# A change to a kernel

A Trainium2 kernel in Tile for eight cores. Each change is traced through the code before it is run; then its result is given, and at the end why.

## The inputs

From the reference program:

~~~python
D_MODEL = 1024
BATCH = 1
SEQ = 1024
DEPTH = 1
CHUNK = 64
Q_BLOCK = 128
PLE_DIM = 256
DEEPNORM_ALPHA = (2 * DEPTH) ** 0.25
DEEPNORM_BETA = (8 * DEPTH) ** -0.25
LN_EPS = 1e-5
RMS_EPS = 1e-6
MIX_WIDTH = D_MODEL
HEAD_DIM = 64
POOL_WIDTH = MIX_WIDTH // 4
POOL_GROUPS = 4
POOL_GROUP_DIM = POOL_WIDTH // POOL_GROUPS
POOL_WINDOWS = (2, 4, 8, 16)
SSD_WIDTH = 3 * MIX_WIDTH // 8
SSD_HEADS = SSD_WIDTH // HEAD_DIM
SSD_GROUPS = 2
SSD_STATE = 128
SSD_CONV = 4
SSD_XBC_WIDTH = SSD_WIDTH + 2 * SSD_GROUPS * SSD_STATE
SB_WIDTH = MIX_WIDTH - POOL_WIDTH - SSD_WIDTH
SB_HEADS = SB_WIDTH // HEAD_DIM
COL_POOL = 0
COL_Z = COL_POOL + POOL_WIDTH
COL_XBC = COL_Z + SSD_WIDTH
COL_DT = COL_XBC + SSD_XBC_WIDTH
COL_Q = COL_DT + SSD_HEADS
COL_K = COL_Q + SB_WIDTH
COL_V = COL_K + SB_WIDTH
IN_COLS = COL_V + SB_WIDTH
D_FF = ((8 * D_MODEL // 3 + 255) // 256) * 256
FFN_CONV = 3
kernel_name = 'hybrid_pool_ssd_stickbreak_deepnorm_trunk'
~~~

The reference program's inputs, by name, type and shape, before any split over the cores:

~~~text
x: bfloat16 [1, 1024, 1024]
p: bfloat16 [1, 1, 1024, 256]
w_in: bfloat16 [1, 1024, 2694]
pool_w: bfloat16 [1, 4, 64, 64]
pool_scale: bfloat16 [1, 256]
ssd_conv_w: bfloat16 [1, 4, 896]
ssd_conv_b: bfloat16 [1, 896]
ssd_dt_bias: bfloat16 [1, 6]
ssd_a_log: bfloat16 [1, 6]
ssd_d: bfloat16 [1, 6]
ssd_norm_w: bfloat16 [1, 384]
w_out: bfloat16 [1, 1024, 1024]
ln1_g: bfloat16 [1, 1024]
ln1_b: bfloat16 [1, 1024]
ffn_w_up: bfloat16 [1, 1024, 5632]
ffn_conv_w: bfloat16 [1, 3, 5632]
ffn_conv_b: bfloat16 [1, 5632]
ffn_w_down: bfloat16 [1, 2816, 1024]
ln2_g: bfloat16 [1, 1024]
ln2_b: bfloat16 [1, 1024]
ple_w_gate: bfloat16 [1, 1024, 1024]
ple_w_proj: bfloat16 [1, 256, 1024]
~~~

## The kernel

This version passes the check below. Parts that the changes do not touch are left out, as marked.

~~~python
from contextlib import ExitStack
import concourse.bass as bass
import concourse.tile as tile
from concourse import mybir
from concourse.libnrt import CoreAddress, get_dma_mask_from_physical, logical_to_physical_core_id
BF = mybir.dt.bfloat16
F32 = mybir.dt.float32
ACT = mybir.ActivationFunctionType
OP = mybir.AluOpType
GROUPS = [list(range(8))]
ALPHA = 2.0 ** 0.25
NEG = -1.0e30
DEP = mybir.DependencyInfo(mybir.DependencyClass.Sync, mybir.DependencyReason.DATA)
_DUMP = ()
def input_shard_spec():
    return {}
def kernel(tc, ins, outs):
    nc = tc.nc
    es = ExitStack()
    ds = bass.ds
    pid_s = nc.sync.partition_id()
    pid_v = nc.vector.partition_id()
    pid_a = nc.scalar.partition_id()
    cst = es.enter_context(tc.sbuf_pool(name="cst", bufs=1))
    wts = es.enter_context(tc.sbuf_pool(name="wts", bufs=1))
    dmp = [0]
    def dump(name, ap, parts=128):
# ... lines 28 to 32 left out
        t = cst.tile([128, 1024], BF, name="dump")
        nc.vector.memset(t[:], 0.0)
        dst = t[0:parts, 0:n]
# ... lines 36 to 41 left out
        dmp[0] += 1
    def exchange(out_ap, in_ap, repeat=None, rearrange=None, stream=None):
        with tc.collective(replica_groups=GROUPS, shared_outs=[out_ap], sems=1, stream=stream) as cc:
            inc = cc.remote_dma_broadcast_einops(
                out_ap, in_ap, remote_sem=cc.sems[0], repeat=repeat, rearrange=rearrange)
            cc.wait_inc(cc.sems[0], inc, acquire=[out_ap])
    def after(inst, *earlier):
        for e in earlier:
            tc.add_manual_dep(inst.ins, e.ins.name, DEP, reason="load order")
    pre = []
    def load(out, in_, *gates, depth=4):
        d = nc.sync.dma_start(out=out, in_=in_)
        after(d, *gates)
        if len(pre) >= depth:
            after(d, pre[-depth])
        pre.append(d)
        return d
    x = ins["x"][0]
    win = ins["w_in"][0].rearrange("(k p) c -> p k c", p=128)
    xkv = cst.tile([128, 1024], BF, name="xkv")
    xtok = cst.tile([128, 1024], BF, name="xtok")
    xhal = cst.tile([32, 1024], BF, name="xhal")
    ms = ExitStack()
    ET = mybir.EngineType
# ... lines 66 to 70 left out
    wxa = wip.tile([128, 8, 512], BF, name="wxa")
    wxb = wip.tile([128, 8, 384], BF, name="wxb")
    wdt = wip.tile([128, 8, 6], BF, name="wdt")
    wk = wip.tile([128, 8, 384], BF, name="wk")
    wv = wip.tile([128, 8, 384], BF, name="wv")
    wq = wip.tile([128, 8, 384], BF, name="wq")
    wp = wip.tile([128, 8, 256], BF, name="wp")
    dg = wip.tile([128, 28, 128], BF, name="dg", tag="dgz")
    prmc = cst.tile([28, 128], BF, name="prmc")
    prm = cst.tile([21, 128], BF, name="prm")
    cbr = mxp.tile([128, 896], BF, name="cbr")
    nc.vector.memset(cbr[:], 0.0)
    hp = cst.tile([128, 3, 6], BF, name="hp")
    pwb = cst.tile([128, 2, 128], BF, name="pwb")
    rows = lambda h: h[:].flatten().rearrange("(t p) -> t p", p=128)
    mhalf = cst.tile([128, 2], F32, name="mhalf")
    nc.vector.memset(mhalf[:], -0.5)
    warm = cst.tile([128, 2], F32, name="warm")
    nc.scalar.activation(warm[:], mhalf[:], ACT.Softplus)
    nc.scalar.dma_start(out=xhal[0:16, :], in_=x[ds((pid_a * 64 + 1008) % 1024, 16), :])
    nc.scalar.dma_start(out=xhal[16:32, :], in_=x[ds(pid_a * 64 + 496, 16), :])
    nc.scalar.dma_start(out=prmc[:], in_=rows(ins["ssd_conv_w"]))
    for i, n in enumerate(("ssd_dt_bias", "ssd_a_log")):
        nc.scalar.dma_start(out=hp[:, i, :], in_=ins[n][0].partition_broadcast(128))
    nc.scalar.dma_start(out=cbr[0:1, :], in_=ins["ssd_conv_b"][0:1, :])
    nc.scalar.dma_start(out=wdt[:], in_=win[:, :, 1536:1542])
    nc.sync.dma_start(out=wxa[:, 0:4, :], in_=win[:, 0:4, 640:1152])
# ... lines 98 to 105 left out
    nc.sync.dma_start(out=wp[:], in_=win[:, :, 0:256])
    nc.sync.dma_start(out=hp[:, 2, :], in_=ins["ssd_d"][0].partition_broadcast(128))
    nc.sync.dma_start(out=prm[0:2, :], in_=rows(ins["pool_scale"]))
    nc.sync.dma_start(out=prm[2:5, :], in_=rows(ins["ssd_norm_w"]))
    nc.sync.dma_start(out=prm[5:13, :], in_=rows(ins["ln1_g"]))
    nc.sync.dma_start(out=prm[13:21, :], in_=rows(ins["ln1_b"]))
    wrm = mxp.tile([128, 512], BF, name="wrm")
    nc.vector.memset(wrm[:], 0.0)
    ident = cst.tile([128, 128], BF, name="ident")
    nc.gpsimd.memset(ident[:], 1.0)
    nc.gpsimd.affine_select(out=ident[:], in_=ident[:], compare_op=OP.is_equal, fill=0.0,
                            base=0, pattern=[[-1, 128]], channel_multiplier=1)
    nones = cst.tile([128, 128], BF, name="nones")
    nc.vector.memset(nones[:], -1.0)
    ones = cst.tile([128, 128], F32, name="ones")
    nc.vector.memset(ones[:], 1.0)
    ahi = 1.1875
    al = cst.tile([128, 2, 128], BF, name="al")
    for i, v in enumerate((ahi, ALPHA - ahi)):
        nc.gpsimd.tensor_scalar(al[:, i, :], ident[:], v, None, OP.mult)
    idh = cst.tile([128, 128], BF, name="idh")
    nc.gpsimd.tensor_scalar(idh[:], ident[:], 0.5, None, OP.mult)
    hrow = cst.tile([128, 128], BF, name="hrow")
    nc.vector.memset(hrow[:], 0.5)
    blk = cst.tile([128, 2], F32, name="blk")
# ... lines 131 to 133 left out
    nzt = cst.tile([128, 8], F32, name="nzt")
    nc.vector.memset(nzt[:], 1.0)
    nc.vector.memset(nzt[:, 0:1], 0.0)
    nz = cst.tile([128, 1], F32, name="nz")
    nc.vector.tensor_copy(nz[:], nzt[:, ds(pid_v, 1)])
    iz = cst.tile([128, 1], F32, name="iz")
    nc.vector.tensor_scalar(iz[:], nz[:], -1.0, 1.0, OP.mult, OP.add)
    qz = mxp.tile([128, 3, 2, 128], BF, name="qz")
    nc.vector.memset(qz[0:64, :, 1, :], 0.0)
    nc.vector.memset(qz[64:128, :, 0, :], 0.0)
    hsend = mxp.tile([128, 8, 2, 48], BF, name="hsend")
    nc.vector.memset(hsend[:, 0, 0, :], 0.0)
    acc3 = mxp.tile([128, 768], BF, name="acc3")
    accv = acc3[:].rearrange("p (h c) -> p h c", c=128)
    nc.vector.memset(accv[:, :, 0:64], 0.0)
    m1 = cst.tile([128, 128], F32, name="m1")
    nc.gpsimd.affine_select(out=m1[:], in_=ones[:], compare_op=OP.is_gt, fill=0.0,
                            base=0, pattern=[[-1, 128]], channel_multiplier=1)
    nc.gpsimd.memset(m1[64:128, 0:64], 0.0)
    m2 = cst.tile([128, 128], F32, name="m2")
    nc.gpsimd.affine_select(out=m2[:], in_=ones[:], compare_op=OP.is_ge, fill=0.0,
                            base=0, pattern=[[1, 128]], channel_multiplier=-1)
    nc.gpsimd.memset(m2[0:64, 64:128], 0.0)
    ngm = cst.tile([128, 128], BF, name="ngm")
    nc.gpsimd.memset(ngm[:], 0.0)
    nc.gpsimd.affine_select(out=ngm[:], in_=ngm[:], compare_op=OP.is_ge, fill=NEG,
                            base=0, pattern=[[1, 128]], channel_multiplier=-1)
    nc.gpsimd.memset(ngm[0:64, 64:128], NEG)
    wtab = cst.tile([128, 896], BF, name="wtab")
    nc.gpsimd.memset(wtab[:], 0.0)
    nc.gpsimd.affine_select(out=wtab[:], in_=wtab[:], compare_op=OP.is_gt, fill=NEG,
                            base=-384, pattern=[[1, 896]], channel_multiplier=-1)
    ntri = cst.tile([128, 128], BF, name="ntri")
    nc.gpsimd.memset(ntri[:], -1.0)
    nc.gpsimd.affine_select(out=ntri[:], in_=ntri[:], compare_op=OP.is_ge, fill=0.0,
                            base=0, pattern=[[-1, 128]], channel_multiplier=1)
    cnt = cst.tile([128, 2, 64], F32, name="cnt")
    nc.gpsimd.iota(cnt[:], pattern=[[0, 2], [1, 64]], base=1, channel_multiplier=0,
                   allow_small_or_imprecise_dtypes=True)
    nc.gpsimd.memset(pwb[:], 0.0)
    for g in range(4):
        o = 64 * (g % 2)
        nc.sync.dma_start(out=pwb[o:o + 64, g // 2, o:o + 64], in_=ins["pool_w"][0, g])
    psu = es.enter_context(tc.psum_pool(name="psu", bufs=2))
    psm = es.enter_context(tc.psum_pool(name="psm", bufs=3))
    pso = es.enter_context(tc.psum_pool(name="pso", bufs=1))
    def pt(shape, dt=F32, name="m"):
        return psm.tile(shape, dt, name=name, tag="m")
    def spin(n):
        w = psu.tile([128, 512], F32, name="spin", tag="u")
        for i in range(n):
            nc.tensor.matmul(w[:], lhsT=wrm[:, 0:128], rhs=wrm[:], start=True, stop=True)
    spin(8)
    xT = mxp.tile([128, 8, 2, 80], BF, name="xT")
    pab = [pt([128, 4, 2, 64], BF) for i in range(2)]
    for k in range(8):
        nc.tensor.transpose(pab[k // 4][:, k % 4, :, :].rearrange("p b t -> p (b t)"), xtok[:, k * 128:(k + 1) * 128], ident[:])
    p1 = pt([128, 8, 32], BF)
    for k in range(8):
        nc.tensor.transpose(p1[:, k, :], xhal[:, k * 128:(k + 1) * 128], ident[0:32, 0:32])
    xTm = mxp.tile([128, 8, 128], BF, name="xTm")
# ... lines 195 to 203 left out
    pcc = cst.tile([128, 28], F32, name="pcc")
    nc.vector.tensor_copy(pcc[:], pcv[:])
    dg = wip.tile([128, 28, 128], BF, name="dg", tag="dgz")
# ... lines 207 to 216 left out
    u = mxp.tile([128, 7, 2, 67], BF, name="u")
# ... lines 218 to 227 left out
    xkT = mxp.tile([128, 8, 128], BF, name="xkT")
    pxk = [psu.tile([128, 4, 128], BF, name="pxk", tag="u") for i in range(2)]
# ... lines 230 to 236 left out
    dtr = mxp.tile([128, 6], F32, name="dtr")
    nc.vector.tensor_add(dtr[:], pdt[:], hp[:, 0, :])
    dt = mxp.tile([128, 6], F32, name="dt")
    nc.scalar.activation(dt[:], dtr[:], ACT.Softplus)
    ea_log = mxp.tile([128, 6], F32, name="ea_log")
    nc.scalar.activation(ea_log[:], hp[:, 1, :], ACT.Exp)
    adt = mxp.tile([128, 6], F32, name="adt")
    nc.vector.scalar_tensor_tensor(adt[:], dt[:], -1.0, ea_log[:], OP.mult, OP.mult)
    adt2 = mxp.tile([128, 2, 6], F32, name="adt2")
    for b in range(2):
        nc.vector.tensor_scalar(adt2[:, b, :], adt[:], blk[:, b:b + 1], None, OP.mult)
    adtM = mxp.tile([128, 6, 128], F32, name="adtM", tag="adtM")
    nc.gpsimd.tensor_tensor(adtM[:], m2[:].unsqueeze(1).to_broadcast([128, 6, 128]),
                            adt[:].unsqueeze(2).to_broadcast([128, 6, 128]), OP.mult)
    kvE = mxp.tile([128, 8, 768], BF, name="kvE")
    srecv = mxp.tile([128, 8, 108], F32, name="srecv")
    hprev = mxp.tile([128, 8, 2, 48], BF, name="hprev")
    ce = ExitStack()
    cc = ce.enter_context(tc.collective(replica_groups=GROUPS, shared_outs=[kvE[:], srecv[:], hprev[:]], sems=3))
    def send(i, out_ap, in_ap, **kw):
        inc = cc.remote_dma_broadcast_einops(out_ap, in_ap, remote_sem=cc.sems[i], **kw)
        cc.wait_inc(cc.sems[i], inc, acquire=[out_ap])
    kvs = mxp.tile([128, 768], BF, name="kvs")
    pk = pt([128, 3, 128])
# ... lines 261 to 265 left out
    cmask = cst.tile([128, 4, 64], BF, name="cmask")
    for j in range(4):
        nc.vector.tensor_copy(cmask[:, j, :], wtab[:, ds(pid_v * 64 + (384 - 128 * j), 64)])
    inv = cst.tile([128, 2, 2, 64], F32, name="inv")
    for t in range(2):
        for hf in range(2):
# ... lines 272 to 275 left out
    icnt = cst.tile([128, 2, 64], F32, name="icnt")
# ... lines 277 to 289 left out
    dec = mxp.tile([128, 4, 6], F32, name="dec")
    nc.scalar.activation(dec[:], pdd[:], ACT.Exp)
    tot = dec[:, 2:4, :]
    E6 = mxp.tile([128, 6, 128], BF, name="E6")
    G6 = mxp.tile([128, 6, 128], BF, name="G6")
    def block_decays(g):
        pde = psu.tile([128, 3, 128], F32, name="pde", tag="u")
        nc.tensor.matmul(pde[:], lhsT=m1[:], rhs=adtM[:, 3 * g:3 * g + 3, :], start=True, stop=False)
        nc.tensor.matmul(pde[:], lhsT=ident[:], rhs=ngm[:].unsqueeze(1).to_broadcast([128, 3, 128]),
                         start=False, stop=True)
        nc.scalar.activation(E6[:, 3 * g:3 * g + 3, :], pde[:], ACT.Exp)
    th = mxp.tile([128, 7, 128], F32, name="th", tag="th")
    xa = mxp.tile([128, 7, 128], BF, name="xa")
    fl = lambda a: a.rearrange("p t c -> p (t c)")
    pcs = []
    for t0, t1 in ((0, 4), (4, 7)):
        pc_ = psu.tile([128, 4, 128], F32, name="pconv", tag="u")
# ... lines 307 to 330 left out
    xst = mxp.tile([128, 6, 64], BF, name="xst")
    nc.vector.tensor_copy(xst[:].rearrange("p h c -> p (h c)"), ptr[:, 0:3, :].rearrange("p t c -> p (t c)"))
    btok = mxp.tile([128, 2, 128], BF, name="btok")
# ... lines 334 to 336 left out
    u0 = mxp.tile([128, 2, 2, 80], F32, name="u0")
    pu = psu.tile([128, 2, 160], F32, name="pu", tag="u")
# ... lines 339 to 342 left out
    xdt = mxp.tile([128, 6, 64], BF, name="xdt")
    nc.vector.tensor_tensor(xdt[:], xst[:], bch(dt[:]), OP.mult)
    xdd = mxp.tile([128, 6, 64], BF, name="xdd")
    nc.vector.tensor_tensor(xdd[:], xdt[:], bch(dec[:, 0, :]), OP.mult)
    nc.scalar.copy(u0[:], pu[:].rearrange("p t (b c) -> p t b c", b=2))
    ssend = mxp.tile([128, 8, 108], F32, name="ssend")
    nc.gpsimd.tensor_copy(ssend[:, :, 96:108],
                          tot.rearrange("p b h -> p (b h)").unsqueeze(1).to_broadcast([128, 8, 12]))
    xsD = mxp.tile([128, 6, 64], BF, name="xsD")
    def block_states():
        for b in range(2):
            pst = pt([128, 384])
# ... lines 355 to 368 left out
    wz = wip.tile([128, 8, 384], BF, name="wz", tag="dgz")
    load(wz[:, 0:4, :], win[:, 0:4, 256:640], sst)
    load(wz[:, 4:8, :], win[:, 4:8, 256:640], sst)
    wo = wts.tile([128, 8, 1024], BF, name="wo")
# ... lines 373 to 375 left out
    wpj = wts.tile([128, 2, 1024], BF, name="wpj")
    for k in range(2):
        load(wpj[:, k, :], ins["ple_w_proj"][0, k * 128:k * 128 + 128, :])
    ptok = cst.tile([128, 256], BF, name="ptok")
    load(ptok[0:64, :], ins["p"][0, 0][ds(pid_s * 64, 64), :])
    load(ptok[64:128, :], ins["p"][0, 0][ds(pid_s * 64 + 512, 64), :])
    wg = wts.tile([128, 8, 1024], BF, name="wg")
# ... lines 383 to 385 left out
    fprm = cst.tile([8, 352], BF, name="fprm")
# ... lines 387 to 392 left out
    wup = wts.tile([128, 8, 2, 352], BF, name="wup")
# ... lines 394 to 397 left out
    units = [(7, 6), (5, 4), (3,), (2,), (1,), (0,)]
    def scores(ps, u):
        if len(u) == 2:
            for s, kb in enumerate(u):
# ... lines 402 to 420 left out
    s2 = mxp.tile([128, 2, 2, 80], F32, name="s2")
    s4 = mxp.tile([128, 2, 2, 80], F32, name="s4")
    s8 = mxp.tile([128, 2, 80], F32, name="s8")
    s16 = mxp.tile([128, 2, 80], F32, name="s16")
    pw = mxp.tile([128, 2, 2, 64], F32, name="pw")
    pd = mxp.tile([128, 2, 2, 64], BF, name="pd")
# ... lines 427 to 429 left out
    H = lambda L, s: L[:, s * 384:(s + 1) * 384]
# ... lines 431 to 433 left out
    zt = mxp.tile([128, 384], F32, name="zt")
    zg = mxp.tile([128, 384], F32, name="zg")
    pz = pu = None
    for i, un in enumerate(units):
        ps = psu.tile([128, 768], F32, name="ps", tag="u")
        scores(ps, un)
        kept[i] = ps
        L = mxp.tile([128, 768], BF, name="L%d" % i)
        nc.scalar.activation(L[:], ps[:], ACT.Softplus)
        Ls.append(L)
        if i == 1:
            a5 = mxp.tile([128, 384], BF, name="a5")
            nc.vector.tensor_add(a5[:], H(Ls[0], 0), H(Ls[0], 1))
            a4 = mxp.tile([128, 384], BF, name="a4")
# ... lines 448 to 450 left out
            sdec = mxp.tile([128, 6, 8, 16], F32, name="sdec", tag="th")
            ssta = mxp.tile([128, 6, 8, 16], F32, name="ssta", tag="adtM")
            sout = mxp.tile([128, 6, 8, 16], F32, name="sout")
# ... lines 454 to 469 left out
        if 2 <= i < 5:
            nacc = mxp.tile([128, 768], BF, name="acc%d" % (4 - i))
# ... lines 472 to 482 left out
    po = pso.tile([128, 3, 128], F32, name="po", tag="po")
    def seg(ps, a, b, lhsT, rhs_of):
        c = a
        while c < b:
            e = min(b, (c // 512 + 1) * 512)
            nc.tensor.matmul(ps[:, c:e], lhsT=lhsT, rhs=rhs_of(c, e), start=False, stop=True, skip_group_check=True)
            c = e
    def weights(i):
# ... lines 491 to 493 left out
        else:
            ps = psu.tile([128, 768], F32, name="ps", tag="u")
# ... lines 496 to 504 left out
        W = wpool.tile([128, 768], BF, name="W")
        nc.scalar.activation(W[:], ps[:], ACT.Exp)
        return W
    def values(i, W, first, last):
        un = units[i]
        for h in range(6):
            o = 64 * (h % 2)
            vl = lambda kb: kvE[:, kb, 384 + h * 64:384 + h * 64 + 64]
            def mm(c0, c1, kb, rhs):
                nc.tensor.matmul(po[o:o + 64, h // 2, c0:c1], lhsT=vl(kb), rhs=rhs,
                                 start=first and h < 2, stop=last, skip_group_check=True)
# ... lines 516 to 520 left out
    mixT = cst.tile([128, 8, 128], BF, name="mixT")
    y1 = mxp.tile([128, 6, 64], F32, name="y1")
    hg = mxp.tile([128, 384], F32, name="hg")
    sq = mxp.tile([128, 384], F32, name="sq")
    ss = mxp.tile([128, 2], F32, name="ss")
    hgn = mxp.tile([128, 384], BF, name="hgn")
    Wt = {}
    order = [4, 5, 0, 1, 2, 3]
    for n, i in enumerate(order):
        Wt[i] = weights(i)
        if n == 0:
                pprm = pt([128, 21], BF)
                nc.tensor.transpose(pprm[:], prm[:], ident[0:21, 0:21])
                pc = cst.tile([128, 21], F32, name="pc")
# ... lines 535 to 547 left out
        if n == 3:
# ... lines 549 to 558 left out
            for g in range(2):
                nc.scalar.activation(sq[:, g * 192:(g + 1) * 192], hg[:, g * 192:(g + 1) * 192], ACT.Square,
                                     accum_out=ss[:, g:g + 1])
            nc.vector.tensor_scalar(ss[:], ss[:], 1.0 / 192.0, 1e-6, OP.mult, OP.add)
            gp.tensor_tensor(ss[:], ss[:], mhalf[:], OP.pow)
            for g in range(2):
                nc.vector.tensor_scalar(hgn[:, g * 192:(g + 1) * 192], hg[:, g * 192:(g + 1) * 192], ss[:, g:g + 1],
                                        None, OP.mult)
        if n == 4:
            pmx = pt([128, 2, 128])
            for t in range(2):
                nc.tensor.matmul(pmx[:, t, :], lhsT=pwb[:, t, :], rhs=pd[:, t, :, :].rearrange("p b c -> p (b c)"),
                                 start=True, stop=True)
            for t in range(2):
                nc.vector.tensor_scalar(mixT[:, t, :], pmx[:, t, :], pc[:, t:t + 1], None, OP.mult)
        if n == 5:
            pth = pt([128, 3, 128], BF)
            for t in range(3):
                nc.tensor.transpose(pth[:, t, :], hgn[:, t * 128:(t + 1) * 128], ident[:])
            for t in range(3):
                nc.vector.tensor_scalar(mixT[:, 2 + t, :], pth[:, t, :], pc[:, 2 + t:3 + t], None, OP.mult)
        if n >= 1:
            values(order[n - 1], Wt[order[n - 1]], n == 1, False)
    wi.close()
    ltp = es.enter_context(tc.sbuf_pool(name="ltp", bufs=1, side="right", reuse_waits="tile"))
    bc = ltp.tile([128, 2, 1024], BF, name="bc")
    st = cst.tile([128, 2, 6], F32, name="st")
    pwo = [pt([128, 512]) for n in range(2)]
    for n in range(2):
        for i in range(2):
            nc.tensor.matmul(pwo[n][:], lhsT=al[:, i, :], rhs=xtok[:, n * 512:(n + 1) * 512], start=i == 0, stop=False)
    for k in range(5):
        for n in range(2):
            nc.tensor.matmul(pwo[n][:], lhsT=mixT[:, k, :], rhs=wo[:, k, n * 512:(n + 1) * 512], start=False, stop=False)
    values(3, Wt[3], False, True)
    for t in range(3):
        nc.vector.tensor_copy(mixT[:, 5 + t, :], po[:, t, :])
    pT = cst.tile([128, 2, 128], BF, name="pT")
    pp = psu.tile([128, 2, 128], BF, name="pp", tag="u")
    for k in range(2):
        nc.tensor.transpose(pp[:, k, :], ptok[:, k * 128:(k + 1) * 128], ident[:])
    nc.scalar.copy(pT[:], pp[:])
    dump("mixT", mixT[:])
    for n in range(2):
        for k in range(5, 8):
            nc.tensor.matmul(pwo[n][:], lhsT=mixT[:, k, :], rhs=wo[:, k, n * 512:(n + 1) * 512], start=False, stop=k == 7)
        nc.vector.bn_stats(st[:, n, :], pwo[n][:])
    def ln_scale(st):
        mv = cst.tile([128, 2], F32, name="mv")
        nc.vector.bn_aggr(mv[:], st[:].rearrange("p a b -> p (a b)"))
        rs = cst.tile([128, 1], F32, name="rs")
        nc.vector.tensor_scalar(rs[:], mv[:, 1:2], 1e-5, None, OP.add)
        nc.gpsimd.tensor_tensor(rs[:], rs[:], mhalf[:, 0:1], OP.pow)
        return mv, rs
    ppj = psu.tile([128, 1024], F32, name="pf", tag="u")
    for n in range(2):
# ... lines 615 to 617 left out
    p1 = pt([128, 3, 8], BF)
    for t in range(3):
        n = 128 if t < 2 else 96
        nc.tensor.transpose(p1[0:n, t, :], fprm[:, t * 128:t * 128 + n], ident[0:8, 0:8])
    spin(3)
    mv, rs = ln_scale(st)
    xh = cst.tile([128, 1024], BF, name="xh")
    x1s = cst.tile([128, 8, 128], BF, name="x1s")
    xm = [cst.tile([128, 512], F32, name="xm%d" % n) for n in range(2)]
    nmu = cst.tile([128, 1], F32, name="nmu")
    nc.vector.tensor_scalar(nmu[:], mv[:, 0:1], -1.0, None, OP.mult)
    nc.scalar.activation(xm[1][:], pwo[1][:], ACT.Identity, bias=nmu[:])
    nc.vector.tensor_scalar(xm[0][:], pwo[0][:], mv[:, 0:1], None, OP.subtract)
    for q in range(4):
        src = xm[q // 2][:, (q % 2) * 256:(q % 2) * 256 + 256]
        nc.vector.tensor_scalar(xh[:, q * 256:q * 256 + 256], src, rs[:], None, OP.mult)
    fc = cst.tile([128, 3, 8], F32, name="fc")
    nc.vector.tensor_copy(fc[:, 0:2, :], p1[:, 0:2, :])
    nc.vector.tensor_copy(fc[0:96, 2, :], p1[0:96, 2, :])
    for n in range(2):
        for hf in range(2):
            pool, tag = ((psm, "m"), (pso, "po"), (psu, "u"), (psm, "m"))[2 * n + hf]
            pxh = pool.tile([128, 2, 128], BF, name="pxh", tag=tag)
            ks = [4 * n + 2 * hf + i for i in range(2)]
            for i, k in enumerate(ks):
                nc.tensor.transpose(pxh[:, i, :], xh[:, k * 128:(k + 1) * 128], ident[:])
            for i, k in enumerate(ks):
                o, src = x1s[:, k, :], pxh[:, i, :]
                if hf:
                    nc.scalar.activation(o, src, ACT.Identity, bias=pc[:, 13 + k:14 + k], scale=pc[:, 5 + k:6 + k])
                else:
                    nc.vector.tensor_scalar(o, src, pc[:, 5 + k:6 + k], pc[:, 13 + k:14 + k], OP.mult, OP.add)
    pj = cst.tile([128, 1024], BF, name="pj")
    nc.scalar.copy(pj[:], ppj[:])
    ms.close()
    mx.close()
    ms = ExitStack()
    ms.enter_context(tc.manual_schedule(engines={ET.PE, ET.Activation, ET.DVE, ET.Pool}))
    fx = es.enter_context(tc.sbuf_pool(name="fx", bufs=1))
    wdn = [ltp.tile([128, 8, 1024], BF, name="wdn%d" % t) for t in range(2)]
    dsrc = ins["ffn_w_down"][0].rearrange("(r q) c -> r q c", r=8)
    def load_dn(tl, t, *gate):
        n = 128 if t < 2 else 96
        for r in range(0, 8, 2):
            load(tl[0:n, r:r + 2, :], dsrc[r:r + 2, t * 128:t * 128 + n, :].rearrange("r q c -> q r c"),
                 *gate)
    wdn.append(fx.tile([128, 8, 1024], BF, name="wdn2"))
    x1E = fx.tile([128, 2, 8, 4, 128], BF, name="x1E", tag="big")
    with tc.collective(replica_groups=GROUPS, shared_outs=[x1E[:]], sems=2, stream="x1") as cc:
        for b in range(2):
            dst = x1E[:, b].rearrange("p r k c -> p r (k c)")
            inc = cc.remote_dma_broadcast_einops(
                dst, x1s[:, 4 * b:4 * b + 4, :].rearrange("p k c -> p (k c)"), remote_sem=cc.sems[b],
                repeat="R p f -> S p R f")
            cc.wait_inc(cc.sems[b], inc, acquire=[dst])
    x1T = lambda k: x1s[:, k, :]
    sg = fx.tile([128, 1024], F32, name="sg")
    pgt = [pt([128, 512]) for n in range(2)]
    for h in range(2):
        for n in range(2):
            for k in range(4 * h, 4 * h + 4):
                nc.tensor.matmul(pgt[n][:], lhsT=x1T(k), rhs=wg[:, k, n * 512:(n + 1) * 512],
                                 start=k == 0, stop=k == 7)
    for n in range(2):
        nc.scalar.activation(sg[:, n * 512:(n + 1) * 512], pgt[n][:], ACT.Tanh, scale=0.5)
    ple = fx.tile([128, 1024], BF, name="ple")
    nc.vector.scalar_tensor_tensor(ple[:], sg[:], 1.0, pj[:], OP.add, OP.mult)
    pdn = [pt([128, 512]) for n in range(2)]
    for k in range(8):
        for i in range(2):
            nc.tensor.matmul(pdn[k // 4][:, (k % 4) * 128:(k % 4 + 1) * 128], lhsT=x1T(k), rhs=al[:, i, :],
                             start=k % 4 == 0 and i == 0, stop=False, skip_group_check=True)
    cbuf = es.enter_context(tc.sbuf_pool(name="cbuf", bufs=2))
    ffr = []
    mms = []
    def up(pf, g, t, n, ks):
        for b in range(2):
            for k in ks:
                mms.append(nc.tensor.matmul(
                    pf[0:n, b * 512:(b + 1) * 512], lhsT=wup[:, k, g, t * 128:t * 128 + n],
                    rhs=x1E[:, k // 4, :, k % 4, b * 64:(b + 1) * 64], start=k == 0, stop=k == 7))
    for t in range(3):
        n = 128 if t < 2 else 96
        cs = []
        for g in range(2):
            pf = psu.tile([128, 1024], F32, name="pf", tag="u")
            for ks in (range(4), range(4, 8)) if t == 0 and g == 0 else (range(8),):
                up(pf, g, t, n, ks)
            if t == 0 and g == 0:
                for i in range(3):
                    load_dn(wdn[i], i, mms[-1])
                for i, nm in enumerate(("ln2_g", "ln2_b")):
                    load(bc[:, i, :], ins[nm][0].partition_broadcast(128))
            c = cbuf.tile([128, 1024], F32, name="c%d" % g)
            nc.scalar.activation(c[0:n, :], pf[0:n, :], ACT.Identity, bias=fc[0:n, t, 6 + g:7 + g],
                                 scale=fc[0:n, t, 4 + g:5 + g])
            nc.vector.scalar_tensor_tensor(c[0:n, 1:1024], pf[0:n, 0:1023], fc[0:n, t, 2 + g:3 + g], c[0:n, 1:1024],
                                           OP.mult, OP.add)
            nc.vector.scalar_tensor_tensor(c[0:n, 2:1024], pf[0:n, 0:1022], fc[0:n, t, g:g + 1], c[0:n, 2:1024],
                                           OP.mult, OP.add)
            cs.append(c)
        sl = cbuf.tile([128, 1024], F32, name="sl")
        nc.scalar.activation(sl[0:n, :], cs[0][0:n, :], ACT.Silu)
        asd = fx.tile([128, 8, 2, 64], BF, name="asd%d" % t)
        nc.vector.tensor_tensor(asd[0:n].rearrange("p s b c -> p b s c"),
                                sl[0:n, :].rearrange("p (b s c) -> p b s c", b=2, s=8),
                                cs[1][0:n, :].rearrange("p (b s c) -> p b s c", b=2, s=8), OP.mult)
        fr = fx.tile([128, 8, 128], BF, name="ffr%d" % t)
        exchange(fr[0:n], asd[0:n].rearrange("p s b c -> p s (b c)"), rearrange="R p S f -> S p R f",
                 stream="a%d" % t)
        ffr.append(fr)
    for n in range(2):
        nc.tensor.matmul(pdn[n][:], lhsT=idh[:], rhs=ple[:, n * 512:(n + 1) * 512],
                         start=False, stop=False, skip_group_check=True)
    for t in range(3):
        n = 128 if t < 2 else 96
        for hf in range(2):
            for r in range(8):
                w = 512 if t < 2 or hf == 0 else 256
                nc.tensor.matmul(pdn[hf][:, 0:w], lhsT=ffr[t][0:n, r, :],
                                 rhs=wdn[t][0:n, r, hf * 512:hf * 512 + w],
                                 start=False, stop=t == 2 and r == 7, skip_group_check=True)
    for r in range(8):
        nc.tensor.matmul(pdn[1][:, 256:512], lhsT=ffr[2][0:96, r, :], rhs=wdn[2][0:96, r, 768:1024],
                         start=False, stop=r == 7, skip_group_check=True)
    st2 = cst.tile([128, 3, 6], F32, name="st2")
    nc.vector.bn_stats(st2[:, 0, :], pdn[0][:])
    for n in range(2):
        nc.vector.bn_stats(st2[:, 1 + n, :], pdn[1][:, n * 256:n * 256 + 256])
    mv, rs = ln_scale(st2)
    nmr = cst.tile([128, 1], F32, name="nmr2")
    cuts = ((0, 256), (256, 512), (512, 1024))
    fin = [fx.tile([128, b - a], BF, name="fin%d" % n) for n, (a, b) in enumerate(cuts)]
    xo = [fx.tile([128, b - a], F32 if n < 2 else BF, name="xo%d" % n) for n, (a, b) in enumerate(cuts)]
    for n, (a, b) in enumerate(cuts[:2]):
        nc.vector.scalar_tensor_tensor(xo[n][:], pdn[0][:, a:b], mv[:, 0:1], bc[:, 0, a:b], OP.subtract, OP.mult)
    nc.vector.scalar_tensor_tensor(nmr[:], mv[:, 0:1], -1.0, rs[:], OP.mult, OP.mult)
    nc.scalar.activation(xo[2][:], pdn[1][:], ACT.Identity, bias=nmr[:], scale=rs[:])
    for n, (a, b) in enumerate(cuts[:2]):
        nc.vector.scalar_tensor_tensor(fin[n][:], xo[n][:], rs[:], bc[:, 1, a:b], OP.mult, OP.add)
    nc.vector.tensor_mul(fin[2][:], xo[2][:], bc[:, 0, 512:1024])
    nc.vector.tensor_add(fin[2][:], fin[2][:], bc[:, 1, 512:1024])
    finE = [fx.tile([128, 8, b - a], BF, name="finE%d" % n) for n, (a, b) in enumerate(cuts)]
    def store(n, r, src):
        for b, q in enumerate((nc.sync, nc.scalar)):
            dst = outs[0][0, b * 512:(b + 1) * 512, cuts[n][0]:cuts[n][1]].rearrange("(r i) c -> i r c", r=8)
            q.dma_start(out=dst[:, r, :], in_=src[b * 64:b * 64 + 64])
    ms.close()
    with tc.collective(replica_groups=GROUPS, shared_outs=[f[:] for f in finE], sems=3, stream="out") as cc:
        for arm in tc.SwitchCoreId([ET.Pool, ET.SP, ET.Activation], n=128):
            rank = arm.logical % 8
            base = arm.logical - rank
            root = logical_to_physical_core_id(base, arm.node_id_4)
            to = CoreAddress.from_physical(root)
            mask = lambda c: get_dma_mask_from_physical(logical_to_physical_core_id(c, arm.node_id_4), root)
            if rank:
                for n in range(3):
                    cc.remote_dma(finE[n][:, rank, :], fin[n][:], remote_sem=cc.sems[n], pid=to.pnc,
                                  routing_id=to.rid, dma_engine_mask=mask(arm.logical))
            else:
                cc.wait_entry_barrier(synchronizes=[f[:] for f in finE])
                total = sum(bin(mask(base + r)).count("1") for r in range(1, 8))
                for n in range(3):
                    cc.wait_inc(cc.sems[n], total, acquire=[finE[n][:]])
                with tc.manual_schedule(engines={ET.SP, ET.Activation}):
                    store(0, 0, fin[0][:])
                    store(1, 0, fin[1][:])
                    store(2, 0, fin[2][:])
                    store(0, slice(1, 8), finE[0][:, 1:8, :])
                    store(1, slice(1, 8), finE[1][:, 1:8, :])
                    store(2, slice(1, 8), finE[2][:, 1:8, :])
    es.close()
~~~

## The check

Each version is built for the chip and then run in the instruction-level simulator with its race detector on. The run must end, and the outputs must be finite and agree with the reference within bounds. A version can fail by a data race, a semaphore race, a deadlock, NaN or inf, wrong values, a read of memory that it has not written, or a refusal by the build. The simulator fills memory that was never written with NaN and refuses most reads of bytes that still belong to an earlier tile. Tile gives a tile its slot at its first write; tiles of one tag take their slots in the order in which the code first writes them, while other ready work may be reordered; a deadlock over slots is found when the kernel is built.

## Change 1, to the kernel above

~~~diff
--- before.py
+++ after.py
@@ -125,6 +125,8 @@
         nc.gpsimd.tensor_scalar(al[:, i, :], ident[:], v, None, OP.mult)
     idh = cst.tile([128, 128], BF, name="idh")
     nc.gpsimd.tensor_scalar(idh[:], ident[:], 0.5, None, OP.mult)
+    zr = cst.tile([128, 2], BF, name="zr")
+    nc.vector.memset(zr[:], 0.0)
     hrow = cst.tile([128, 128], BF, name="hrow")
     nc.vector.memset(hrow[:], 0.5)
     blk = cst.tile([128, 2], F32, name="blk")
@@ -615,11 +617,17 @@
         for k in range(2):
             nc.tensor.matmul(ppj[:, n * 512:(n + 1) * 512], lhsT=pT[:, k, :], rhs=wpj[:, k, n * 512:(n + 1) * 512],
                              start=k == 0, stop=k == 1)
-    p1 = pt([128, 3, 8], BF)
-    for t in range(3):
-        n = 128 if t < 2 else 96
-        nc.tensor.transpose(p1[0:n, t, :], fprm[:, t * 128:t * 128 + n], ident[0:8, 0:8])
-    spin(3)
+    p1 = pt([128, 2, 8], BF)
+    for t in range(2):
+        nc.tensor.transpose(p1[:, t, :], fprm[:, t * 128:t * 128 + 128], ident[0:8, 0:8])
+    pfx = pso.tile([128, 2, 4], F32, name="pfx", tag="po")
+    for q in range(2):
+        nc.tensor.matmul(pfx[q * 64:q * 64 + 64, 0, :], lhsT=fprm[:, 256:320], rhs=ident[0:8, q:8:2],
+                         start=True, stop=True)
+    for q in range(4):
+        nc.tensor.matmul(pfx[q * 32:q * 32 + 32, 1, :], lhsT=fprm[:, 320:352], rhs=ident[0:8, q % 2:8:2],
+                         start=True, stop=True)
+    spin(2)
     mv, rs = ln_scale(st)
     xh = cst.tile([128, 1024], BF, name="xh")
     x1s = cst.tile([128, 8, 128], BF, name="x1s")
@@ -627,13 +635,14 @@
     nmu = cst.tile([128, 1], F32, name="nmu")
     nc.vector.tensor_scalar(nmu[:], mv[:, 0:1], -1.0, None, OP.mult)
     nc.scalar.activation(xm[1][:], pwo[1][:], ACT.Identity, bias=nmu[:])
+    fc = cst.tile([128, 2, 8], F32, name="fc")
+    nc.scalar.copy(fc[:], p1[:])
+    fcx = cst.tile([128, 2, 4], F32, name="fcx")
+    nc.scalar.copy(fcx[:], pfx[:])
     nc.vector.tensor_scalar(xm[0][:], pwo[0][:], mv[:, 0:1], None, OP.subtract)
     for q in range(4):
         src = xm[q // 2][:, (q % 2) * 256:(q % 2) * 256 + 256]
         nc.vector.tensor_scalar(xh[:, q * 256:q * 256 + 256], src, rs[:], None, OP.mult)
-    fc = cst.tile([128, 3, 8], F32, name="fc")
-    nc.vector.tensor_copy(fc[:, 0:2, :], p1[:, 0:2, :])
-    nc.vector.tensor_copy(fc[0:96, 2, :], p1[0:96, 2, :])
     for n in range(2):
         for hf in range(2):
             pool, tag = ((psm, "m"), (pso, "po"), (psu, "u"), (psm, "m"))[2 * n + hf]
@@ -670,6 +679,10 @@
                 dst, x1s[:, 4 * b:4 * b + 4, :].rearrange("p k c -> p (k c)"), remote_sem=cc.sems[b],
                 repeat="R p f -> S p R f")
             cc.wait_inc(cc.sems[b], inc, acquire=[dst])
+    wnx = fx.tile([128, 8, 192], BF, name="wnx")
+    for g in range(2):
+        nc.gpsimd.tensor_copy(wnx[:, :, g * 64:g * 64 + 64], wup[:, :, g, 256:320])
+        nc.gpsimd.tensor_copy(wnx[:, :, 128 + g * 32:160 + g * 32], wup[:, :, g, 320:352])
     x1T = lambda k: x1s[:, k, :]
     sg = fx.tile([128, 1024], F32, name="sg")
     pgt = [pt([128, 512]) for n in range(2)]
@@ -682,88 +695,122 @@
         nc.scalar.activation(sg[:, n * 512:(n + 1) * 512], pgt[n][:], ACT.Tanh, scale=0.5)
     ple = fx.tile([128, 1024], BF, name="ple")
     nc.vector.scalar_tensor_tensor(ple[:], sg[:], 1.0, pj[:], OP.add, OP.mult)
-    pdn = [pt([128, 512]) for n in range(2)]
-    for k in range(8):
-        for i in range(2):
-            nc.tensor.matmul(pdn[k // 4][:, (k % 4) * 128:(k % 4 + 1) * 128], lhsT=x1T(k), rhs=al[:, i, :],
-                             start=k % 4 == 0 and i == 0, stop=False, skip_group_check=True)
+    cuts = ((0, 512), (512, 768), (768, 1024))
+    pdn = [pt([128, b - a]) for a, b in cuts]
+    for n, (a, b) in enumerate(cuts):
+        for k in range(a // 128, b // 128):
+            for i in range(2):
+                nc.tensor.matmul(pdn[n][:, k * 128 - a:k * 128 + 128 - a], lhsT=x1T(k), rhs=al[:, i, :],
+                                 start=k * 128 == a and i == 0, stop=False, skip_group_check=True)
     cbuf = es.enter_context(tc.sbuf_pool(name="cbuf", bufs=2))
     ffr = []
-    mms = []
-    def up(pf, g, t, n, ks):
+    def taps(c, pf, col, w, first):
+        for lag in (1, 2):
+            o = lag if first else 0
+            nc.vector.scalar_tensor_tensor(c[:, o:w], pf[:, col + o - lag:col + w - lag], w1(lag), c[:, o:w], OP.mult, OP.add)
+    def act_send(t, fr, asd, n):
+        exchange(fr[0:n], asd[0:n].rearrange("p s b c -> p s (b c)"), rearrange="R p S f -> S p R f",
+                 stream="a%d" % t)
+    for t in range(3):
+        asd = fx.tile([128, 8, 2, 64], BF, name="asd%d" % t)
+        fr = fx.tile([128, 8, 128], BF, name="ffr%d" % t)
+        ffr.append(fr)
+        if t < 2:
+            cs = []
+            for g in range(2):
+                pf = psu.tile([128, 1024], F32, name="pf", tag="u")
+                for ks in (range(4), range(4, 8)) if t == 0 and g == 0 else (range(8),):
+                    for b in range(2):
+                        for k in ks:
+                            mm = nc.tensor.matmul(
+                                pf[:, b * 512:(b + 1) * 512], lhsT=wup[:, k, g, t * 128:t * 128 + 128],
+                                rhs=x1E[:, k // 4, :, k % 4, b * 64:(b + 1) * 64], start=k == 0, stop=k == 7)
+                if t == 0 and g == 0:
+                    for i in range(3):
+                        load_dn(wdn[i], i, mm)
+                    for i, nm in enumerate(("ln2_g", "ln2_b")):
+                        load(bc[:, i, :], ins[nm][0].partition_broadcast(128))
+                c = cbuf.tile([128, 1024], F32, name="c%d" % g)
+                nc.scalar.activation(c[:], pf[:], ACT.Identity, bias=fc[:, t, 6 + g:7 + g], scale=fc[:, t, 4 + g:5 + g])
+                w1 = lambda lag: fc[:, t, 4 - 2 * lag + g:5 - 2 * lag + g]
+                taps(c, pf, 0, 1024, True)
+                cs.append(c)
+            sl = cbuf.tile([128, 1024], F32, name="sl")
+            nc.scalar.activation(sl[:], cs[0][:], ACT.Silu)
+            nc.vector.tensor_tensor(asd[:].rearrange("p s b c -> p b s c"),
+                                    sl[:].rearrange("p (b s c) -> p b s c", b=2, s=8),
+                                    cs[1][:].rearrange("p (b s c) -> p b s c", b=2, s=8), OP.mult)
+            act_send(t, fr, asd, 128)
+            continue
+        px = psu.tile([128, 1024], F32, name="pf", tag="u")
         for b in range(2):
-            for k in ks:
-                mms.append(nc.tensor.matmul(
-                    pf[0:n, b * 512:(b + 1) * 512], lhsT=wup[:, k, g, t * 128:t * 128 + n],
-                    rhs=x1E[:, k // 4, :, k % 4, b * 64:(b + 1) * 64], start=k == 0, stop=k == 7))
+            for k in range(8):
+                nc.tensor.matmul(px[:, b * 512:(b + 1) * 512], lhsT=wnx[:, k, 0:128],
+                                 rhs=x1E[:, k // 4, :, k % 4, b * 64:(b + 1) * 64], start=k == 0, stop=k == 7)
+        cx = cbuf.tile([128, 1024], F32, name="c0")
+        nc.scalar.activation(cx[:], px[:], ACT.Identity, bias=fcx[:, 0, 3:4], scale=fcx[:, 0, 2:3])
+        w1 = lambda lag: fcx[:, 0, 2 - lag:3 - lag]
+        taps(cx, px, 0, 1024, True)
+        py = psu.tile([128, 1024], F32, name="pf", tag="u")
+        for k in range(8):
+            for b in range(2):
+                nc.tensor.matmul(py[b * 64:b * 64 + 64, 512:1024], lhsT=wnx[:, k, 128:192],
+                                 rhs=x1E[:, k // 4, :, k % 4, b * 64:(b + 1) * 64], start=k == 0, stop=k == 7)
+        for k in range(8):
+            for b in range(2):
+                nc.tensor.matmul(py[b * 64:b * 64 + 64, 510:512], lhsT=wnx[:, k, 128:192],
+                                 rhs=x1E[:, k // 4, 7, k % 4, 62:64] if b else zr[:], start=k == 0, stop=k == 7)
+        cy = cbuf.tile([128, 1024], F32, name="c1")
+        nc.scalar.activation(cy[:, 0:512], py[:, 512:1024], ACT.Identity, bias=fcx[:, 1, 3:4], scale=fcx[:, 1, 2:3])
+        w1 = lambda lag: fcx[:, 1, 2 - lag:3 - lag]
+        taps(cy, py, 512, 512, False)
+        sl = cbuf.tile([128, 1024], F32, name="sl")
+        nc.scalar.activation(sl[64:128, :], cx[0:64, :], ACT.Silu)
+        sy = fx.tile([128, 512], F32, name="sy")
+        for b in range(2):
+            nc.scalar.activation(sy[b * 64 + 32:b * 64 + 64, :], cy[b * 64:b * 64 + 32, 0:512], ACT.Silu)
+        nc.vector.tensor_tensor(asd[0:64].rearrange("p s b c -> p b s c"),
+                                sl[64:128, :].rearrange("p (b s c) -> p b s c", b=2, s=8),
+                                cx[64:128, :].rearrange("p (b s c) -> p b s c", b=2, s=8), OP.mult)
+        for b in range(2):
+            q = slice(b * 64 + 32, b * 64 + 64)
+            nc.vector.tensor_tensor(asd[64:96, :, b, :], sy[q, :].rearrange("p (s c) -> p s c", s=8),
+                                    cy[q, 0:512].rearrange("p (s c) -> p s c", s=8), OP.mult)
+        act_send(t, fr, asd, 96)
+    for n, (a, b) in enumerate(cuts):
+        nc.tensor.matmul(pdn[n][:], lhsT=idh[:], rhs=ple[:, a:b], start=False, stop=False, skip_group_check=True)
+    st2 = cst.tile([128, 3, 6], F32, name="st2")
     for t in range(3):
         n = 128 if t < 2 else 96
-        cs = []
-        for g in range(2):
-            pf = psu.tile([128, 1024], F32, name="pf", tag="u")
-            for ks in (range(4), range(4, 8)) if t == 0 and g == 0 else (range(8),):
-                up(pf, g, t, n, ks)
-            if t == 0 and g == 0:
-                for i in range(3):
-                    load_dn(wdn[i], i, mms[-1])
-                for i, nm in enumerate(("ln2_g", "ln2_b")):
-                    load(bc[:, i, :], ins[nm][0].partition_broadcast(128))
-            c = cbuf.tile([128, 1024], F32, name="c%d" % g)
-            nc.scalar.activation(c[0:n, :], pf[0:n, :], ACT.Identity, bias=fc[0:n, t, 6 + g:7 + g],
-                                 scale=fc[0:n, t, 4 + g:5 + g])
-            nc.vector.scalar_tensor_tensor(c[0:n, 1:1024], pf[0:n, 0:1023], fc[0:n, t, 2 + g:3 + g], c[0:n, 1:1024],
-                                           OP.mult, OP.add)
-            nc.vector.scalar_tensor_tensor(c[0:n, 2:1024], pf[0:n, 0:1022], fc[0:n, t, g:g + 1], c[0:n, 2:1024],
-                                           OP.mult, OP.add)
-            cs.append(c)
-        sl = cbuf.tile([128, 1024], F32, name="sl")
-        nc.scalar.activation(sl[0:n, :], cs[0][0:n, :], ACT.Silu)
-        asd = fx.tile([128, 8, 2, 64], BF, name="asd%d" % t)
-        nc.vector.tensor_tensor(asd[0:n].rearrange("p s b c -> p b s c"),
-                                sl[0:n, :].rearrange("p (b s c) -> p b s c", b=2, s=8),
-                                cs[1][0:n, :].rearrange("p (b s c) -> p b s c", b=2, s=8), OP.mult)
-        fr = fx.tile([128, 8, 128], BF, name="ffr%d" % t)
-        exchange(fr[0:n], asd[0:n].rearrange("p s b c -> p s (b c)"), rearrange="R p S f -> S p R f",
-                 stream="a%d" % t)
-        ffr.append(fr)
-    for n in range(2):
-        nc.tensor.matmul(pdn[n][:], lhsT=idh[:], rhs=ple[:, n * 512:(n + 1) * 512],
-                         start=False, stop=False, skip_group_check=True)
-    for t in range(3):
-        n = 128 if t < 2 else 96
-        for hf in range(2):
+        for m, (a, b) in enumerate(cuts):
             for r in range(8):
-                w = 512 if t < 2 or hf == 0 else 256
-                nc.tensor.matmul(pdn[hf][:, 0:w], lhsT=ffr[t][0:n, r, :],
-                                 rhs=wdn[t][0:n, r, hf * 512:hf * 512 + w],
+                nc.tensor.matmul(pdn[m][:], lhsT=ffr[t][0:n, r, :], rhs=wdn[t][0:n, r, a:b],
                                  start=False, stop=t == 2 and r == 7, skip_group_check=True)
-    for r in range(8):
-        nc.tensor.matmul(pdn[1][:, 256:512], lhsT=ffr[2][0:96, r, :], rhs=wdn[2][0:96, r, 768:1024],
-                         start=False, stop=r == 7, skip_group_check=True)
-    st2 = cst.tile([128, 3, 6], F32, name="st2")
-    nc.vector.bn_stats(st2[:, 0, :], pdn[0][:])
-    for n in range(2):
-        nc.vector.bn_stats(st2[:, 1 + n, :], pdn[1][:, n * 256:n * 256 + 256])
+            if t == 2:
+                nc.vector.bn_stats(st2[:, m, :], pdn[m][:])
     mv, rs = ln_scale(st2)
     nmr = cst.tile([128, 1], F32, name="nmr2")
-    cuts = ((0, 256), (256, 512), (512, 1024))
-    fin = [fx.tile([128, b - a], BF, name="fin%d" % n) for n, (a, b) in enumerate(cuts)]
-    xo = [fx.tile([128, b - a], F32 if n < 2 else BF, name="xo%d" % n) for n, (a, b) in enumerate(cuts)]
-    for n, (a, b) in enumerate(cuts[:2]):
-        nc.vector.scalar_tensor_tensor(xo[n][:], pdn[0][:, a:b], mv[:, 0:1], bc[:, 0, a:b], OP.subtract, OP.mult)
+    fin = fx.tile([128, 1024], BF, name="fin")
+    xo = fx.tile([128, 1024], F32, name="xo")
+    xp = fx.tile([128, 512], BF, name="xp")
+    parts = ((0, 256), (256, 512), (512, 1024))
+    for a, b in parts[:2]:
+        nc.vector.scalar_tensor_tensor(xo[:, a:b], pdn[0][:, a:b], mv[:, 0:1], bc[:, 0, a:b], OP.subtract, OP.mult)
     nc.vector.scalar_tensor_tensor(nmr[:], mv[:, 0:1], -1.0, rs[:], OP.mult, OP.mult)
-    nc.scalar.activation(xo[2][:], pdn[1][:], ACT.Identity, bias=nmr[:], scale=rs[:])
-    for n, (a, b) in enumerate(cuts[:2]):
-        nc.vector.scalar_tensor_tensor(fin[n][:], xo[n][:], rs[:], bc[:, 1, a:b], OP.mult, OP.add)
-    nc.vector.tensor_mul(fin[2][:], xo[2][:], bc[:, 0, 512:1024])
-    nc.vector.tensor_add(fin[2][:], fin[2][:], bc[:, 1, 512:1024])
-    finE = [fx.tile([128, 8, b - a], BF, name="finE%d" % n) for n, (a, b) in enumerate(cuts)]
-    def store(n, r, src):
+    for n in range(2):
+        nc.scalar.activation(xp[:, n * 256:n * 256 + 256], pdn[1 + n][:], ACT.Identity, bias=nmr[:], scale=rs[:])
+    for a, b in parts[:2]:
+        nc.vector.scalar_tensor_tensor(fin[:, a:b], xo[:, a:b], rs[:], bc[:, 1, a:b], OP.mult, OP.add)
+    nc.vector.tensor_mul(fin[:, 512:1024], xp[:], bc[:, 0, 512:1024])
+    nc.vector.tensor_add(fin[:, 512:1024], fin[:, 512:1024], bc[:, 1, 512:1024])
+    finE = fx.tile([128, 8, 1024], BF, name="finE", tag="big")
+    fe = [finE[:, :, a:b] for a, b in parts]
+    def store(cs, r, src):
         for b, q in enumerate((nc.sync, nc.scalar)):
-            dst = outs[0][0, b * 512:(b + 1) * 512, cuts[n][0]:cuts[n][1]].rearrange("(r i) c -> i r c", r=8)
+            dst = outs[0][0, b * 512:(b + 1) * 512, cs[0]:cs[1]].rearrange("(r i) c -> i r c", r=8)
             q.dma_start(out=dst[:, r, :], in_=src[b * 64:b * 64 + 64])
     ms.close()
-    with tc.collective(replica_groups=GROUPS, shared_outs=[f[:] for f in finE], sems=3, stream="out") as cc:
+    with tc.collective(replica_groups=GROUPS, shared_outs=[finE[:]], sems=3, stream="out") as cc:
         for arm in tc.SwitchCoreId([ET.Pool, ET.SP, ET.Activation], n=128):
             rank = arm.logical % 8
             base = arm.logical - rank
@@ -772,18 +819,17 @@
             mask = lambda c: get_dma_mask_from_physical(logical_to_physical_core_id(c, arm.node_id_4), root)
             if rank:
                 for n in range(3):
-                    cc.remote_dma(finE[n][:, rank, :], fin[n][:], remote_sem=cc.sems[n], pid=to.pnc,
+                    cc.remote_dma(fe[n][:, rank, :], fin[:, parts[n][0]:parts[n][1]], remote_sem=cc.sems[n], pid=to.pnc,
                                   routing_id=to.rid, dma_engine_mask=mask(arm.logical))
             else:
-                cc.wait_entry_barrier(synchronizes=[f[:] for f in finE])
+                cc.wait_entry_barrier(synchronizes=[finE[:]])
                 total = sum(bin(mask(base + r)).count("1") for r in range(1, 8))
                 for n in range(3):
-                    cc.wait_inc(cc.sems[n], total, acquire=[finE[n][:]])
+                    cc.wait_inc(cc.sems[n], total, acquire=[fe[n]])
                 with tc.manual_schedule(engines={ET.SP, ET.Activation}):
-                    store(0, 0, fin[0][:])
-                    store(1, 0, fin[1][:])
-                    store(2, 0, fin[2][:])
-                    store(0, slice(1, 8), finE[0][:, 1:8, :])
-                    store(1, slice(1, 8), finE[1][:, 1:8, :])
-                    store(2, slice(1, 8), finE[2][:, 1:8, :])
+                    store((0, 512), 0, fin[:, 0:512])
+                    store(parts[0], slice(1, 8), fe[0][:, 1:8, :])
+                    store(parts[2], 0, fin[:, 512:1024])
+                    for n in range(1, 3):
+                        store(parts[n], slice(1, 8), fe[n][:, 1:8, :])
     es.close()
~~~

### Trace

**1. Hunks in order.**
- `zr` [128,2] BF in cst, zeroed on DVE.
- `p1` shrinks to [128,2,8]. `pfx` [128,2,4] F32 goes in pso tag "po", written by six small matmuls. `spin(3)` becomes `spin(2)`.
- `fc` [128,2,8] and `fcx` [128,2,4] are copied on ScalarE. The two DVE copies go.
- `wnx` [128,8,192] BF in fx, filled by four Pool copies from `wup`.
- `pdn` becomes three psm tag "m" tiles, 512, 256 and 256 wide.
- The FFN loop: t=0,1 full width. t=2 uses `px` (64 channels × 2 g), `py` (32 channels × 2 g × 2 token halves), `cx`, `cy`, `sy`.
- Down projection by `cuts`. `fin`, `xo` and `xp` are single tiles. `finE` takes fx tag "big", shared with `x1E`. `fe` holds slices of it, and the stores are regrouped.

**2. zr.** It is read only as `else zr[:]`, after `nc.vector.memset(zr[:], 0.0)`. Both columns are written. Closed.

**3. pfx.** Does every element get written, and legally? For index 0, q=0 writes partitions 0–63 and q=1 writes 64–127. For index 1, the four q write 0–31, 32–63, 64–95 and 96–127. lhsT has 8 partitions and 64 or 32 columns, starting at column tiles 0/64 and 0/32/64/96. The rhs `ident[0:8, q:8:2]` is [8,4], both operands are bf16 and the output is F32. Element i at parity q is therefore `fprm` row 2i+q. Each matmul is `start=True, stop=True`. The Trainium skill's PSUM page says that such a start clears bits and not data, so index 0 survives the index 1 starts. `nc.scalar.copy(fcx[:], pfx[:])` reads written data.

**4. Slots around pfx.** Can "po" stall in a cycle? The old `po` is last read by `nc.vector.tensor_copy(mixT[:, 5 + t, :], po[:, t, :])`, before `pfx`. The next "po" tile is the second `pxh`, which needs the ScalarE copy of `fcx`. That copy waits for PE matmuls issued before `spin(2)` and stands on ScalarE behind the `xm[1]` activation, which waits for `nmu` from DVE; neither of these waits for `pxh`. In tag "m", `pwo` ×2 and `p1` fill three slots. The first `pxh` needs one of them released by `xm` or by the `fc` copy, and neither waits for `pxh`. No cycle.

**5. fc.** After the change it is read only with t in {0,1}, and `p1[:, t, :]` writes both. Each transpose has 8 two-byte outputs, an even count. Closed.

**6. wnx.** Columns 0:64 are g0 channels 256..319, 64:128 are g1 of the same, 128:160 are g0 channels 320..351, and 160:192 are g1. All 192 are written. Pool touches SBUF only. The copies stand after the x1 collective and before the t=2 matmuls, which depend on them through the tile. Pool's earlier work does not need those matmuls.

**7. pdn slots.** Five psm tiles are first written in the order pgt0, pgt1, pdn0, pdn1, pdn2, over three slots. pdn1 and pdn2 need pgt slots back, released by the Tanh activations. Those wait only for gate matmuls already issued on PE. No later `pt` call exists. Banks: psu 2×2, psm 3, pso 1 = 8, unchanged. For n=1, k=4,5 gives columns 0:128 and 128:256, with start at k=4, i=0. For n=2, k=6,7 gives the same columns. Later writes with start=False overwrite where the bit is clear, then add.

**8. taps, t<2.** For lag 1, o=1: `pf[:, 0:1023]` into `c[:, 1:1024]` with `fc` column 2+g. For lag 2, o=2: `pf[:, 0:1022]` with column g. These equal the removed lines. `w1` is bound before each call.

**9. px/cx.** Partitions 0–63 are g0 and 64–127 are g1. The coefficients are `fcx[:,0,3]` = row 6+g as bias, index 2 = row 4+g, lag 1 → index 1 = row 2+g, and lag 2 → index 0 = row g. They match.

**10. py.** The main group writes bank 1 (columns 512:1024), with half b on partitions b*64 onward. Do the interleaved b groups clear each other? At k=0, b=0 clears quadrants 0–1 and b=1 clears quadrants 2–3. The PSUM page calls groups in different quadrants independent. Columns 510:512 lie in bank 0, so their starts leave bank 1 alone.

Which tokens are they? Column index is b*512 + r*64 + c. Tokens 510 and 511 are b=0, r=7, c=62,63, and the line reads `x1E[:, k // 4, 7, k % 4, 62:64]` for b=1 and zeros for b=0. With `taps(cy, py, 512, 512, False)`, lag 1 reads 511:1023 and lag 2 reads 510:1022. All are written on 128 partitions. Column 509 is never read. The coefficients at index 1 follow parity q%2: partitions 0–31 g0, 32–63 g1, 64–95 g0, 96–127 g1, matching `wnx[:, k, 128:192]`. The group check on these interleaved starts, made without `skip_group_check`, cannot be seen. `values` has starts in both partition halves, though with the check skipped. A small risk remains.

**11. Partition moves.** Silu reads `cx[0:64]` and writes `sl[64:128]`. It also reads `cy[0:32]` / `cy[64:96]` and writes `sy[32:64]` / `sy[96:128]`. All starts are quadrant-aligned. The products take inputs starting both at 64, both at 32 or both at 96, so the different-quadrant rule for two SBUF inputs is not triggered. Unwritten parts of `sl`, `sy` and `cy[:,512:]` are not read. `asd[0:64]` and `asd[64:96]` for b=0,1 fill the 96 partitions that `act_send` reads, with channels 256..351 in order.

**12. cbuf and psu.** Names c0, c1 and sl keep their sizes, two buffers each. `cx` needs the t=0 c0, released by the t=0 Silu, which precedes it on ScalarE. `px` and `py` need the t=1 `pf` tiles, released by taps before theirs on DVE. No wait runs backward.

**13. Down projection and norm.** For each m, rhs is `wdn[t][0:n, r, a:b]`, with widths matching `pdn[m]`. stop comes at t=2, r=7, then bn_stats. The counts 512/256/256 are as before. `xp` columns 0:256 and 256:512 come from pdn[1] and pdn[2], matching `bc` 512:1024. Only xo[:,0:512] is written and read.

**14. finE over x1E.** Both are 16384 bytes. Can a peer write finE on rank 0 while PE there still reads x1E? The last x1E read is the py tail matmul. `shared_outs=[finE[:]]` makes finE's slot depend on x1E's release, and the collective's entry handshake orders senders after it; rank 0 has `wait_entry_barrier(synchronizes=[finE[:]])`. Does that need anything from "out" itself? x1E reads end before the a2 exchange, so no cycle appears. The sender-side handshake is inside the builder. The same form already orders remote writes into the fx pool, which is opened after mx closes. `x1E` itself shows the single-tile, sliced-acquire form. finE[:,0,:] is never read, since the stores take 1:8.

**15. Semaphores and stores.** Three sems, three `remote_dma` calls per sender, and `total` is unchanged per sem. fe[0..2] cover 0:256, 256:512 and 512:1024. Row 0 is stored as 0:512 and 512:1024, and rows 1..7 in three parts. Every output element is written once, and each `fe[n]` read follows its acquire.

**16. Space.** fx gains wnx 3072, sy 2048 and xo+xp 2048 bytes, and loses 16384 through the shared tag. cst changes by tens of bytes. Net smaller.

**17. Weighing.** No fault is found. The riskiest new access is the remote write into the slot that x1E held, closed by the entry barrier on `finE[:]`. Second is the two-column history in `py[:, 510:512]`, closed by the `7, k % 4, 62:64` index and the quadrant rule. The forecast is a pass, with residual risk in checks that are not printed.

Verdict before the run: it passes the check (chance of passing: 80 in 100).

### Result

The version passed the check.

## Why change 1 passed

A near version deadlocked:

~~~text
concourse.bass_interp.DeadlockException: Deadlock detected!
Tile spin_978 (needed by I-979, InstMatmult from kernel.py::187) is waiting for a slot of tag 'u' of pool 'psu' (bufs=2); all of that tag's slots are held by pf_963, pfx_971.
If the tiles on a line above must be live at the same time, raise bufs= for their tag or give some of them another tag.
Core 0, ins I-980, InstMatmult from kernel.py::187 deadlocked waiting for instruction I-979, InstMatmult from kernel.py::187 to start in instruction I-980
Core 0, ins I-999, InstMatmult from kernel.py::648 deadlocked waiting for instruction I-980, InstMatmult from kernel.py::187 to start in instruction I-999
[cut]
~~~

From that version to this one:

~~~diff
--- before.py
+++ after.py
@@ -621,5 +621,5 @@
     for t in range(2):
         nc.tensor.transpose(p1[:, t, :], fprm[:, t * 128:t * 128 + 128], ident[0:8, 0:8])
-    pfx = psu.tile([128, 2, 4], F32, name="pfx", tag="u")
+    pfx = pso.tile([128, 2, 4], F32, name="pfx", tag="po")
     for q in range(2):
         nc.tensor.matmul(pfx[q * 64:q * 64 + 64, 0, :], lhsT=fprm[:, 256:320], rhs=ident[0:8, q:8:2],
@@ -636,4 +636,8 @@
     nc.vector.tensor_scalar(nmu[:], mv[:, 0:1], -1.0, None, OP.mult)
     nc.scalar.activation(xm[1][:], pwo[1][:], ACT.Identity, bias=nmu[:])
+    fc = cst.tile([128, 2, 8], F32, name="fc")
+    nc.scalar.copy(fc[:], p1[:])
+    fcx = cst.tile([128, 2, 4], F32, name="fcx")
+    nc.scalar.copy(fcx[:], pfx[:])
     nc.vector.tensor_scalar(xm[0][:], pwo[0][:], mv[:, 0:1], None, OP.subtract)
     for q in range(4):
@@ -642,5 +646,5 @@
     for n in range(2):
         for hf in range(2):
-            pool, tag = ((psm, "m"), (pso, "po"), (psm, "m"), (psm, "m"))[2 * n + hf]
+            pool, tag = ((psm, "m"), (pso, "po"), (psu, "u"), (psm, "m"))[2 * n + hf]
             pxh = pool.tile([128, 2, 128], BF, name="pxh", tag=tag)
             ks = [4 * n + 2 * hf + i for i in range(2)]
@@ -653,8 +657,4 @@
                 else:
                     nc.vector.tensor_scalar(o, src, pc[:, 5 + k:6 + k], pc[:, 13 + k:14 + k], OP.mult, OP.add)
-    fc = cst.tile([128, 2, 8], F32, name="fc")
-    nc.vector.tensor_copy(fc[:], p1[:])
-    fcx = cst.tile([128, 2, 4], F32, name="fcx")
-    nc.vector.tensor_copy(fcx[:], pfx[:])
     pj = cst.tile([128, 1024], BF, name="pj")
     nc.scalar.copy(pj[:], ppj[:])
~~~

The easiest place to break was the slot taken by `pfx`. Its six matmuls sit on PE between the projection into `ppj` and `spin(2)`. Tag "u" of psu has two buffers. `ppj` (name "pf") holds one until `nc.scalar.copy(pj[:], ppj[:])`, which is written after the `pxh` loop. In the near version `pfx` took the other with `tag="u"`, and its reader, the copy into `fcx`, also stood after that loop.

The `spin` tile then needed a third slot. The message says so: spin_978 waits while pf_963 and pfx_971 hold both. Neither could be released, because their readers follow transposes that follow the spin on PE; the message's last line, I-999 waiting for I-980, is likely one of those transposes.

Here `pfx = pso.tile([128, 2, 4], F32, name="pfx", tag="po")` leaves "u" with `ppj` and `spin`. The old `po` was last read by the `mixT` copies. `nc.scalar.copy(fcx[:], pfx[:])` now stands before the loop, so the second `pxh` can take "po" without waiting on itself. The third `pxh`, moved to "u", takes the slot of `spin`, whose matmuls precede it. The two buffers for tag "u" come from the code and the message; a release comes only after a tile's last access.

On a chip. No chip run of this version is shown, and a pass in the simulator leaves that open.

The trace in hindsight. The forecast was right. Step 4 decided it for "po" and "m", and it named the early `fcx` copy. It did not count tag "u", where `ppj`, `spin` and the third `pxh` share two buffers; the near version failed there. Step 7 recounts as true: three slots hold pgt0, pgt1 and pdn0, so pdn1 and pdn2 do take the pgt slots. Step 16 does too: `xo` is 4096 bytes and `xp` 1024, against 3072 for the old three, so the growth is 2048. Step 14 rested partly on the builder's unseen handshake; the pass settles that and the group check of step 10 for the simulator.

To carry over. When a new PSUM tile joins a tag between a long-lived tile and a later first write, count the tiles of that tag alive at each first write against `bufs`, and where they fill it, check that at least one holder's last access does not depend, directly or through a chain of other instructions (data, slots or a fixed engine order), on the instruction that waits for the slot.
